# A change to a kernel

A Trainium2 kernel in Tile. Each change is traced through the code before it is run; then its result is given, and at the end why.

## The inputs

From the reference program:

~~~python
D_MODEL = 1024
BATCH = 1
SEQ = 1024
DEPTH = 1
D_MIX = D_MODEL
D_RWKV = D_MIX // 2
D_CONV = D_MIX - D_RWKV
HEAD_DIM = 64
N_RWKV_HEADS = D_RWKV // HEAD_DIM
N_CONV_GROUPS = D_CONV // HEAD_DIM
W_LORA = 32
A_LORA = 32
V_LORA = 32
G_LORA = 96
CONV_WIDTH = 31
FFN_CONV_WIDTH = 3
D_FF = 2816
GLU_COLS = 2 * D_CONV
RWKV_COLS = 3 * D_RWKV + W_LORA + A_LORA + G_LORA
COLS_FIRST = GLU_COLS + RWKV_COLS
COLS_REST = COLS_FIRST + V_LORA
RMS_EPS = 1e-6
LN_EPS = 1e-5
GN_EPS = 64e-5
kernel_name = "rwkv7_conformer_hymba_convffn_trunk"
_drawn_inputs = setup_inputs
def setup_inputs(seed: int = 0) -> dict:
    key = jax.random.key(seed)
    ks = iter(jax.random.split(key, 40))
    f32 = jnp.float32
    def nrm(shape, scale):
        return jax.random.normal(next(ks), shape, f32) * scale
    def unif(shape, lo, hi):
        return jax.random.uniform(next(ks), shape, f32, lo, hi)
    L, Lr = DEPTH, DEPTH - 1
    return {
        "x": nrm((BATCH, SEQ, D_MODEL), 1.0),
        "w_in_first": nrm((D_MODEL, COLS_FIRST), D_MODEL ** -0.5),
        "mu_first": unif((RWKV_COLS,), 0.0, 1.0),
        "w_in_rest": nrm((Lr, D_MODEL, COLS_REST), D_MODEL ** -0.5),
        "mu_rest": unif((Lr, RWKV_COLS + V_LORA), 0.0, 1.0),
        "vres_v0": nrm((Lr, D_RWKV), 0.5),
        "vres_up": nrm((Lr, V_LORA, D_RWKV), 0.1),
        "decay_w0": unif((L, D_RWKV), -6.0, 1.0),
        "decay_up": nrm((L, W_LORA, D_RWKV), 0.1),
        "iclr_a0": nrm((L, D_RWKV), 0.5),
        "iclr_up": nrm((L, A_LORA, D_RWKV), 0.1),
        "gate_up": nrm((L, G_LORA, D_RWKV), G_LORA ** -0.5),
        "k_k": 0.85 + nrm((L, D_RWKV), 0.05),
        "k_a": 1.0 + nrm((L, D_RWKV), 0.05),
        "r_k": nrm((L, N_RWKV_HEADS, HEAD_DIM), 0.1),
        "lnx_g": 1.0 + nrm((L, D_RWKV), 0.05),
        "lnx_b": nrm((L, D_RWKV), 0.01),
        "cconv_w": nrm((L, CONV_WIDTH, D_CONV), CONV_WIDTH ** -0.5),
        "cconv_b": nrm((L, D_CONV), 0.01),
        "cln_g": 1.0 + nrm((L, D_CONV), 0.05),
        "cln_b": nrm((L, D_CONV), 0.01),
        "w_out": nrm((L, D_MIX, D_MODEL), D_MIX ** -0.5),
        "norm_pre_mix": 1.0 + nrm((L, D_MODEL), 0.05),
        "norm_post_mix": 1.0 + nrm((L, D_MODEL), 0.05),
        "norm_pre_ffn": 1.0 + nrm((L, D_MODEL), 0.05),
        "norm_post_ffn": 1.0 + nrm((L, D_MODEL), 0.05),
        "ffn_up": nrm((L, D_MODEL, 2 * D_FF), D_MODEL ** -0.5),
        "ffn_conv_w": nrm((L, FFN_CONV_WIDTH, 2 * D_FF), FFN_CONV_WIDTH ** -0.5),
        "ffn_conv_b": nrm((L, 2 * D_FF), 0.01),
        "ffn_down": nrm((L, D_FF, D_MODEL), D_FF ** -0.5),
    }
def setup_inputs(seed=0):
    import zlib
    import numpy as np
    out = dict(_drawn_inputs(seed))
    spreads = {}
    factors = {'decay_up': 3.732, 'lnx_b': 8.0, 'cconv_b': 4.803, 'cln_b': 8.0, 'ffn_conv_b': 7.022}
    for name, (base, spread) in spreads.items():
        noise = np.random.default_rng([zlib.crc32(name.encode()), seed]).standard_normal(out[name].shape)
        drawn = base * np.exp(spread * noise) if base else spread * noise
        out[name] = __import__('jax').numpy.asarray(drawn.astype(out[name].dtype))
    for name, factor in factors.items():
        out[name] = (out[name] * factor).astype(out[name].dtype)
    return out
~~~

## The kernel

This version passes the check below.

~~~python
import math
from contextlib import ExitStack
import numpy as np
import concourse.bacc as bacc
import concourse.bass as bass
import concourse.mybir as mybir
import concourse.tile as tile
from concourse.bass_utils import run_bass_kernel_spmd
F32 = mybir.dt.float32
F32R = mybir.dt.float32r
AF = mybir.ActivationFunctionType
ALU = mybir.AluOpType
AX = mybir.AxisListType
PSUM = bass.MemoryType.PSUM
DRAM = bass.MemoryType.DRAM
P = 128
SEQ = 1024
D = 1024
KT = D // P
HALF = 512
QUARTER = 256
CH = 64
NCH = QUARTER // CH
NH = 8
D_RWKV = 512
D_CONV = 512
W_LORA = 32
A_LORA = 32
G_LORA = 96
CONV_W = 31
D_FF = 2816
FT = D_FF // P
GLU = 2 * D_CONV
RMS_EPS = 1e-6
LN_EPS = 1e-5
GN_EPS = 64e-5
DECAY = math.exp(-0.5)
POOL_TAPS = 9
PARAMS = [
    ("mu_r", 4), ("mu_k", 4), ("mu_v", 4), ("mu_wa", 1), ("mu_g", 1),
    ("k_k", 4), ("k_a", 4), ("r_k", 4), ("lnx_g", 4), ("lnx_b", 4),
    ("w0", 4), ("a0", 4), ("cb", 4), ("cln_g", 4), ("cln_b", 4),
    ("pre_mix", 8), ("pre_ffn", 8), ("cw", 4 * CONV_W),
    ("fw", 3 * 2 * FT), ("fb", 2 * FT),
]
POFF = {}
_o = 0
for _n, _c in PARAMS:
    POFF[_n] = _o
    _o += _c
NPAR = _o
CONSTS = [("ident", 128), ("blk", 128), ("strict", 64), ("incl", 64), ("scan", 512)]
COFF = {}
_o = 0
for _n, _c in CONSTS:
    COFF[_n] = (_o, _o + _c)
    _o += _c
NCONST = _o
def constants():
    c = np.zeros((P, NCONST), np.float32)
    def put(name, v):
        c[:, COFF[name][0]:COFF[name][1]] = v
    i = np.arange(P)
    put("ident", np.eye(P))
    put("blk", (i[:, None] // 64) == (i[None, :] // 64))
    t = np.arange(CH)
    put("strict", (i[:, None] % CH) < t[None, :])
    put("incl", (i[:, None] % CH) <= t[None, :])
    put("scan", (np.arange(512) % CH != 0)[None, :])
    return c
class Trunk:
    def __init__(self, ctx, tc, a, taps=None):
        self.ctx, self.tc, self.nc, self.a = ctx, tc, tc.nc, a
        self.taps = taps or {}
        self.n = 0
    def nm(self, s):
        self.n += 1
        return f"{s}_{self.n}"
    def tap(self, name, ap):
        if name in self.taps:
            self.nc.sync.dma_start(self.taps[name], ap)
    def bank(self):
        return self.psum.tile([P, 512], F32, tag="ps", name=self.nm("ps"))
    def s2(self, shape, dt=F32):
        return self.s2p.tile(shape, dt, tag="s2", name=self.nm("s2"))
    def s4(self, shape, dt=F32):
        return self.s4p.tile(shape, dt, tag="s4", name=self.nm("s4"))
    def par(self, name, j, n=P):
        c = POFF[name] + j
        return self.params[:n, c:c + 1]
    def con(self, name):
        return self.const[:, COFF[name][0]:COFF[name][1]]
    def mm(self, out, lhsT, rhs, start=True, stop=True, skip=False):
        return self.nc.tensor.matmul(out, lhsT, rhs, start=start, stop=stop, skip_group_check=skip)
    def transpose(self, out, in_, n=P):
        self.nc.tensor.transpose(out, in_, self.con("ident")[:n, :n])
    def rstd(self, out, ssum, scale, eps):
        n = out.shape[1]
        v = self.small.tile([P, 8], F32, tag="sm", name=self.nm("var"))
        self.nc.vector.tensor_scalar(v[:, :n], ssum, scale, eps, ALU.mult, ALU.add)
        self.nc.gpsimd.tensor_tensor(out, v[:, :n], self.mhalf[:, :n], ALU.pow)
    def split(self, hi, lo, src):
        self.nc.scalar.copy(hi, src)
        self.nc.vector.tensor_tensor(lo, src, hi.bitcast(F32), ALU.subtract)
    def weight(self, src, shape):
        with self.tc.high_priority():
            raw = self.wp.tile(shape, F32, tag="wr", name=self.nm("wr"))
            self.nc.sync.dma_start(raw, src)
            hi = self.wp.tile(shape, F32R, tag="wh", name=self.nm("wh"))
            lo = self.wp.tile(shape, F32R, tag="wl", name=self.nm("wl"))
            self.split(hi, lo, raw)
        return hi, lo
    def setup(self):
        nc, tc, ctx, a = self.nc, self.tc, self.ctx, self.a
        pool = lambda name, **kw: ctx.enter_context(tc.tile_pool(name=name, bufs=1, **kw))
        self.cp = pool("const")
        self.psum = ctx.enter_context(tc.tile_pool(name="psum", bufs=8, space=PSUM))
        self.small = ctx.enter_context(tc.tile_pool(name="small", bufs=12))
        self.wp = ctx.enter_context(tc.tile_pool(name="wp", bufs=3))
        self.hp = ctx.enter_context(tc.tile_pool(name="hp", bufs=2 * KT))
        self.dp = pool("dram", space=DRAM)
        cp = self.cp
        self.params = cp.tile([P, NPAR], F32, name="params")
        nc.sync.dma_start(self.params, a["params"])
        self.const = cp.tile([P, NCONST], F32, name="const")
        nc.sync.dma_start(self.const, a["consts"])
        self.mhalf = cp.tile([P, 8], F32, name="mhalf")
        nc.gpsimd.memset(self.mhalf, -0.5)
        self.mixd = self.dp.tile([SEQ, D], F32, name="mixd")
        self.x1d = self.dp.tile([SEQ, D], F32, name="x1d")
        self.ssq = cp.tile([P, 8, 2], F32, name="ssq")
    def setup_mixer(self, ctx):
        nc, tc, a = self.nc, self.tc, self.a
        pool = lambda name, bufs=1: ctx.enter_context(tc.tile_pool(name=name, bufs=bufs))
        cp = pool("mconst")
        self.s2p = pool("s2p", 16)
        self.s4p = pool("s4p", 8)
        self.rkvp = pool("rkvp", 6)
        self.cvp = pool("cvp", 4)
        self.m1 = pool("m1", 1)
        self.lora = cp.tile([P, 2, D_RWKV], F32, name="lora")
        nc.sync.dma_start(self.lora, a["lora"])
        n = POFF["k_k"]
        self.omu = cp.tile([P, n], F32, name="omu")
        nc.vector.tensor_scalar(self.omu, self.params[:, :n], -1.0, 1.0, ALU.mult, ALU.add)
        ka = POFF["k_a"]
        self.nka = cp.tile([P, 4], F32, name="nka")
        nc.vector.tensor_scalar(self.nka, self.params[:, ka:ka + 4], -1.0, 1.0, ALU.mult, ALU.add)
        self.blkrk = cp.tile([P, 4, P], F32, name="blkrk")
        for p in range(4):
            nc.vector.tensor_scalar(self.blkrk[:, p], self.con("blk"), self.par("r_k", p), None, ALU.mult)
        self.carry = cp.tile([P, n], F32, name="carry")
        self.ccarry = cp.tile([P, 4, CONV_W - 1], F32, name="ccarry")
    def rows_to_channels(self, rows, gname):
        nc = self.nc
        res = []
        for k in range(KT):
            ps = self.bank()
            for t in range(4):
                self.transpose(ps[:, t * P:(t + 1) * P], rows[t][:, k * P:(k + 1) * P])
            hi = self.hp.tile([P, HALF], F32R, tag="h", name=self.nm("hi"))
            lo = self.hp.tile([P, HALF], F32R, tag="h", name=self.nm("lo"))
            g = self.par(gname, k)
            nc.scalar.activation(hi, ps, AF.Copy, scale=g)
            nc.vector.scalar_tensor_tensor(lo, ps, g, hi.bitcast(F32), ALU.mult, ALU.subtract)
            res.append((hi, lo))
        return res
    def norm_in(self, h):
        nc = self.nc
        rows = []
        for t in range(4):
            x = self.s4([P, D])
            nc.sync.dma_start(x, self.a["x"][h * HALF + t * P:h * HALF + (t + 1) * P, :])
            junk = self.s4([P, D])
            ss = self.small.tile([P, 2], F32, tag="sm", name=self.nm("ss"))
            nc.scalar.activation(junk, x, AF.Square, accum_out=ss[:, 0:1])
            self.rstd(ss[:, 1:2], ss[:, 0:1], 1.0 / D, RMS_EPS)
            nc.scalar.activation(x, x, AF.Copy, scale=ss[:, 1:2])
            rows.append(x)
        return self.rows_to_channels(rows, "pre_mix")
    def project(self, src, m, hs):
        ps = self.bank()
        for j in range(2):
            wh, wl = self.weight(src[j], [P, 4, m])
            for kk in range(4):
                hi, lo = hs[4 * j + kk]
                first, last = j == 0 and kk == 0, j == 1 and kk == 3
                self.mm(ps[:m], wh[:, kk], hi, start=first, stop=False)
                self.mm(ps[:m], wh[:, kk], lo, start=False, stop=False)
                self.mm(ps[:m], wl[:, kk], hi, start=False, stop=last)
        return ps
    def shift(self, ps, out, mu, h, n=P):
        nc = self.nc
        m = self.params[:n, mu:mu + 1]
        with self.tc.high_priority():
            nc.scalar.activation(out, ps[:n], AF.Copy, scale=self.omu[:n, mu:mu + 1])
            if h == 1:
                nc.vector.scalar_tensor_tensor(
                    out[:, 0:1], self.carry[:n, mu:mu + 1], m, out[:, 0:1], ALU.mult, ALU.add)
            else:
                nc.vector.tensor_copy(self.carry[:n, mu:mu + 1], ps[:n, HALF - 1:HALF])
            nc.vector.scalar_tensor_tensor(
                out[:, 1:], ps[:n, :HALF - 1], m, out[:, 1:], ALU.mult, ALU.add)
    def w_in(self, h, hs):
        nc, a = self.nc, self.a
        st = {}
        def lora():
            ps = self.project(a["w_wa"], 64, hs)
            wa = self.m1.tile([64, HALF], F32, tag="wa", name=self.nm("wa"))
            self.shift(ps, wa, POFF["mu_wa"], h, 64)
            nc.scalar.activation(wa[:W_LORA], wa[:W_LORA], AF.Tanh)
            st["wa"] = wa
            ps = self.project(a["w_g"], G_LORA, hs)
            g = self.m1.tile([G_LORA, HALF], F32, tag="gd", name=self.nm("gd"))
            self.shift(ps, g, POFF["mu_g"], h, G_LORA)
            nc.scalar.activation(g, g, AF.Sigmoid)
            st["g"] = g
        def rkv(pp):
            for j, name in enumerate("rkv"):
                t = self.rkvp.tile([P, 2, HALF], F32, tag="rkv", name=self.nm(name))
                for l in range(2):
                    i = 4 * j + 2 * pp + l
                    ps = self.project(a["w_in"][i], P, hs)
                    self.shift(ps, t[:, l], POFF["mu_r"] + i, h)
                st[name, pp] = t
        def glu(i):
            ps2 = self.project(a["w_in"][16 + i], P, hs)
            sg = self.s2([P, HALF])
            with self.tc.high_priority():
                nc.scalar.activation(sg, ps2, AF.Sigmoid)
            ps1 = self.project(a["w_in"][12 + i], P, hs)
            c = self.cvp.tile([P, CONV_W - 1 + HALF], F32, tag="c", name=self.nm("c"))
            if h == 0:
                nc.gpsimd.memset(c[:, :CONV_W - 1], 0.0)
            else:
                nc.gpsimd.tensor_copy(c[:, :CONV_W - 1], self.ccarry[:, i])
            with self.tc.high_priority():
                nc.vector.tensor_tensor(c[:, CONV_W - 1:], ps1, sg, ALU.mult)
            if h == 0:
                nc.gpsimd.tensor_copy(self.ccarry[:, i], c[:, HALF:])
            st["c", i] = c
        if h == 0:
            lora()
            rkv(0)
            rkv(1)
        for i in range(4):
            glu(i)
        if h == 1:
            lora()
            rkv(0)
            rkv(1)
        return st
    def conv(self, st):
        nc = self.nc
        co = self.m1.tile([P, 4, HALF], F32, tag="co", name=self.nm("co"))
        for i in range(4):
            c = st["c", i]
            w = lambda j: self.par("cw", i * CONV_W + j)
            acc, tmp = self.s2([P, HALF]), self.s2([P, HALF])
            nc.gpsimd.tensor_scalar(acc, c[:, :HALF], w(0), self.par("cb", i), ALU.mult, ALU.add)
            for j in range(1, POOL_TAPS):
                nc.gpsimd.tensor_scalar(tmp, c[:, j:j + HALF], w(j), None, ALU.mult)
                nc.gpsimd.tensor_tensor(acc, acc, tmp, ALU.add)
            nc.scalar.activation(co[:, i], c[:, POOL_TAPS:POOL_TAPS + HALF], AF.Copy, scale=w(POOL_TAPS))
            for j in range(POOL_TAPS + 1, CONV_W):
                nc.vector.scalar_tensor_tensor(co[:, i], c[:, j:j + HALF], w(j), co[:, i], ALU.mult, ALU.add)
            nc.vector.tensor_tensor(co[:, i], co[:, i], acc, ALU.add)
        for t in range(4):
            sl = slice(t * P, (t + 1) * P)
            ps = self.bank()
            for i in range(4):
                self.transpose(ps[:, i * P:(i + 1) * P], co[:, i, sl])
            bs = self.small.tile([P, 6], F32, tag="sm", name=self.nm("bs"))
            nc.vector.bn_stats(bs, ps)
            mv = self.small.tile([P, 4], F32, tag="sm", name=self.nm("mv"))
            nc.vector.bn_aggr(mv[:, 0:2], bs)
            self.rstd(mv[:, 2:3], mv[:, 1:2], 1.0, LN_EPS)
            xn = self.s2([P, D_CONV])
            nc.vector.tensor_scalar(xn, ps, mv[:, 0:1], mv[:, 2:3], ALU.subtract, ALU.mult)
            ps = self.bank()
            for i in range(4):
                self.transpose(ps[:, i * P:(i + 1) * P], xn[:, i * P:(i + 1) * P])
            for i in range(4):
                nc.scalar.activation(co[:, i, sl], ps[:, i * P:(i + 1) * P], AF.Silu,
                                     bias=self.par("cln_b", i), scale=self.par("cln_g", i))
        return co
    def wkv(self, q, st, mixr):
        nc = self.nc
        off = (q % 2) * QUARTER
        tok = slice(off, off + QUARTER)
        NU = NCH * NH
        AR, BK, E = [], [], []
        Lq = self.m1.tile([P, NU, CH], F32, tag="L", name=self.nm("L"))
        RT = self.m1.tile([P, NU, CH], F32, tag="RT", name=self.nm("RT"))
        GE = self.small.tile([P, NCH, NH], F32, tag="GE", bufs=2, name=self.nm("GE"))
        Ar = [self.s2([P, NH, CH]) for _ in range(NCH)]
        gg = self.s4([P, 4, QUARTER])
        bvg = self.s4([P, 4, QUARTER])
        w3 = lambda t: t.rearrange("p l (c t) -> p l c t", c=NCH)
        nc.gpsimd.memset(RT[32:64, :, 0:32], 0.0)
        sgs, aas = [], []
        for pp in range(2):
            wf, av = self.bank(), self.bank()
            sg, aa = self.s2([P, 2, QUARTER]), self.s2([P, 2, QUARTER])
            for l in range(2):
                p = 2 * pp + l
                cs = slice(p * P, (p + 1) * P)
                so = slice(l * QUARTER, (l + 1) * QUARTER)
                self.mm(wf[:, so], self.lora[:W_LORA, 0, cs], st["wa"][:W_LORA, tok])
                self.mm(av[:, so], self.lora[W_LORA:64, 0, cs], st["wa"][W_LORA:, tok])
                nc.scalar.activation(sg[:, l], wf[:, so], AF.Sigmoid, bias=self.par("w0", p))
                nc.scalar.activation(aa[:, l], av[:, so], AF.Sigmoid, bias=self.par("a0", p))
            sgs.append(sg)
            aas.append(aa)
        for pp in range(2):
            r, k, v = (st[n, pp][:, :, tok] for n in "rkv")
            sg, aa = sgs[pp], aas[pp]
            flat = lambda t: t.rearrange("p l t -> p (l t)")
            cs = self.s2([P, 2, QUARTER])
            nc.vector.tensor_tensor_scan(flat(cs), self.con("scan"), flat(sg), 0.0, ALU.mult, ALU.add)
            e, ei = self.s2([P, 2, QUARTER]), self.s2([P, 2, QUARTER])
            nc.scalar.activation(e, cs, AF.Exp, scale=-DECAY)
            nc.scalar.activation(ei, cs, AF.Exp, scale=DECAY)
            kk, sq = self.s2([P, 2, QUARTER]), self.s2([P, 2, QUARTER])
            ss = self.bank()
            for l in range(2):
                p = 2 * pp + l
                nc.scalar.activation(kk[:, l], k[:, l], AF.Copy, scale=self.par("k_k", p))
                nc.scalar.activation(sq[:, l], k[:, l], AF.Square, scale=self.par("k_k", p))
            self.mm(ss, self.con("blk"), flat(sq))
            nc.vector.tensor_scalar(flat(sq), ss, 1e-24, None, ALU.max)
            nc.scalar.activation(sq, sq, AF.Ln)
            nc.scalar.activation(sq, sq, AF.Exp, scale=-0.5)
            nc.vector.tensor_tensor(kk, kk, sq, ALU.mult)
            ar = self.s4([P, 2, NCH, 2, CH])
            bk = self.s4([P, 2, NCH, 2, CH])
            nc.vector.tensor_tensor(ar[:, :, :, 0, 1:], w3(kk)[:, :, :, 1:], w3(e)[:, :, :, :CH - 1], ALU.mult)
            nc.gpsimd.tensor_copy(ar[:, :, :, 0, 0:1], w3(kk)[:, :, :, 0:1])
            nc.vector.tensor_tensor(ar[:, :, :, 1, :], w3(r), w3(e), ALU.mult)
            nc.vector.scalar_tensor_tensor(flat(kk), flat(kk), -1.0, flat(aa), ALU.mult, ALU.mult)
            nc.vector.tensor_tensor(bk[:, :, :, 1, :], w3(kk), w3(ei), ALU.mult)
            for l in range(2):
                p = 2 * pp + l
                nc.scalar.activation(aa[:, l], aa[:, l], AF.Identity,
                                     bias=self.nka[:, p:p + 1], scale=self.par("k_a", p))
            nc.vector.tensor_tensor(aa, aa, k, ALU.mult)
            nc.vector.tensor_tensor(bk[:, :, :, 0, :], w3(aa), w3(ei), ALU.mult)
            nc.vector.tensor_tensor(sg, r, aa, ALU.mult)
            bo, gp = self.bank(), self.bank()
            for l in range(2):
                p = 2 * pp + l
                so = slice(l * QUARTER, (l + 1) * QUARTER)
                self.mm(bo[:, so], self.blkrk[:, p], sg[:, l])
                self.mm(gp[:, so], self.lora[:G_LORA, 1, p * P:(p + 1) * P], st["g"][:, tok])
            nc.vector.tensor_tensor(sq, bo.rearrange("p (l t) -> p l t", l=2), v, ALU.mult)
            for l in range(2):
                p = 2 * pp + l
                so = slice(l * QUARTER, (l + 1) * QUARTER)
                nc.scalar.activation(gg[:, p], gp[:, so], AF.Copy, scale=self.par("lnx_g", p))
                nc.vector.scalar_tensor_tensor(bvg[:, p], sq[:, l], self.par("lnx_b", p), gp[:, so], ALU.add, ALU.mult)
            for hd in range(2):
                nc.scalar.copy(GE[64:128, :, 4 * pp + hd:4 * pp + hd + 3:2],
                               w3(e)[64 * hd:64 * hd + 64, :, :, CH - 1].rearrange("p l c -> p c l"))
            AR.append(ar)
            BK.append(bk)
            E.append(e)
        self.tap(f"ar{q}", AR[0])
        self.tap(f"bk{q}", BK[0])
        for c in range(NCH):
            for hd in range(2):
                hp = slice(64 * hd, 64 * hd + 64)
                ps = self.bank()
                for p in range(4):
                    self.mm(ps[:, p * P:(p + 1) * P],
                            BK[p // 2][hp, p % 2, c].rearrange("p a t -> p (a t)"),
                            AR[p // 2][hp, p % 2, c].rearrange("p a t -> p (a t)"))
                pv = ps.rearrange("p (u a t) -> p u a t", u=4, a=2)
                us = slice(c * NH + hd, (c + 1) * NH, 2)
                bc = lambda m, s: self.con(m)[s].unsqueeze(1).broadcast_to([s.stop - s.start, 4, CH])
                nc.scalar.copy(Lq[64:128, us], pv[64:128, :, 0])
                nc.vector.tensor_tensor(Lq[0:64, us], pv[0:64, :, 0], bc("strict", slice(0, 64)), ALU.mult)
                nc.vector.tensor_tensor(Ar[c][:, hd::2], pv[:, :, 1], bc("incl", slice(0, P)), ALU.mult)
        for pp in range(2):
            bv = BK[pp].rearrange("p l c a t -> p (l c) (a t)")
            ge = E[pp].rearrange("p l (c t) -> p (l c) t", c=NCH)[:, :, CH - 1:CH]
            nc.vector.tensor_tensor(bv, bv, ge.broadcast_to([P, 2 * NCH, 2 * CH]), ALU.mult)
        Dq = self.s4([P, 32, 32])
        TP = self.s4([P, NU, 32])
        for b in range(2):
            s = slice(64 + 32 * b, 96 + 32 * b)
            nc.vector.transpose(Dq[s], Lq[s, :, 32 * b:32 * b + 32].rearrange("p u t -> p t u"))
        dv = Dq[64:128]
        nc.gpsimd.affine_select(dv, dv, pattern=[[1, 32], [-1, 32]], compare_op=ALU.is_gt, fill=0.0,
                                base=0, channel_multiplier=0)
        nc.gpsimd.memset(dv.rearrange("p i j -> p (i j)")[:, ::33], 1.0)
        for j in range(1, 31):
            n = 31 - j
            tmp = self.small.tile([P, 256], F32, tag="sub", bufs=2, name=self.nm("sub"))
            tv = tmp[64:128, :n * j].rearrange("p (i c) -> p i c", i=n)
            nc.vector.tensor_tensor(tv, dv[:, j + 1:, j:j + 1].broadcast_to([64, n, j]),
                                    dv[:, j:j + 1, :j].broadcast_to([64, n, j]), ALU.mult)
            nc.vector.tensor_tensor(dv[:, j + 1:, :j], dv[:, j + 1:, :j], tv, ALU.add)
        for b in range(2):
            s = slice(64 + 32 * b, 96 + 32 * b)
            o = slice(32 * b, 32 * b + 32)
            nc.vector.transpose(RT[o, :, o].rearrange("p u i -> p i u"), Dq[s])
        nc.vector.transpose(TP[64:96].rearrange("p u j -> p j u"), Dq[64:96].rearrange("p i j -> p j i"))
        for hf in range(2):
            ps = self.bank()
            for u in range(16):
                g = 16 * hf + u
                self.mm(ps[32:64, u * 32:(u + 1) * 32], Lq[64:96, g, 32:64], TP[64:96, g])
            nc.scalar.copy(TP[32:64, 16 * hf:16 * hf + 16], ps[32:64].rearrange("p (u t) -> p u t", u=16))
            ps = self.bank()
            for u in range(16):
                g = 16 * hf + u
                self.mm(ps[0:32, u * 32:(u + 1) * 32], TP[32:64, g], RT[32:64, g, 32:64])
            nc.scalar.copy(RT[0:32, 16 * hf:16 * hf + 16, 32:64], ps[0:32].rearrange("p (u t) -> p u t", u=16))
        lv = Lq.rearrange("p (c q l d) t -> p q d l c t", c=NCH, q=2, l=2)
        rv = RT.rearrange("p (c q l d) t -> p q d l c t", c=NCH, q=2, l=2)
        for pp in range(2):
            for hd in range(2):
                hp = slice(64 * hd, 64 * hd + 64)
                nc.scalar.copy(lv[64:128, pp, hd], AR[pp][hp, :, :, 0])
                nc.scalar.copy(rv[64:128, pp, hd], AR[pp][hp, :, :, 1])
        self.tap(f"L{q}", Lq)
        self.tap(f"RT{q}", RT)
        for c in range(NCH):
            R = self.R
            self.R = self.s2([P, NH, CH])
            ps = self.bank()
            for p in range(4):
                self.transpose(ps[0:64, p * P:(p + 1) * P],
                               st["v", p // 2][:, p % 2, off + c * CH:off + (c + 1) * CH])
            nc.scalar.copy(R[0:64], ps[0:64].rearrange("p (h t) -> p h t", h=NH))
            BT = self.s2([P, NH, CH])
            ps = self.bank()
            for p in range(4):
                self.transpose(ps[:, p * P:(p + 1) * P],
                               BK[p // 2][:, p % 2, c].rearrange("p a t -> p (a t)"))
            nc.scalar.copy(BT, ps.rearrange("p (h t) -> p h t", h=NH))
            if c % 2 == 0:
                Y = self.bank()
            yr = slice(64 * (c % 2), 64 * (c % 2) + 64)
            first = None
            for g in range(2):
                hs = range(4 * g, 4 * g + 4)
                gs = slice(4 * g, 4 * g + 4)
                xs = self.bank()
                for h in hs:
                    self.mm(xs[0:64, (h % 4) * CH:(h % 4 + 1) * CH], Lq[:, c * NH + h], R[:, h])
                for h in hs:
                    i = self.mm(Y[yr, h * CH:(h + 1) * CH], RT[64:128, c * NH + h], R[64:128, h],
                                start=first is None, stop=False, skip=True)
                    if first is None:
                        first = i
                    else:
                        self.tc.add_manual_dep(
                            i.ins, first.ins.name,
                            mybir.DependencyInfo(mybir.DependencyClass.NoSync, mybir.DependencyReason.DATA),
                            reason="the bank's first matmul clears it")
                X = self.s1.tile([64, 4, CH], F32, tag="X", bufs=2, name=self.nm("X"))
                xv = lambda s, o: xs[s, o:o + 256].rearrange("p (h t) -> p h t", h=4)
                nc.scalar.copy(X, xv(slice(0, 64), 0))
                GS = self.s1.tile([P, 4, CH], F32, tag="GS", bufs=2, name=self.nm("GS"))
                nc.vector.tensor_tensor(GS[64:128], R[64:128, gs],
                                        GE[64:128, c, gs].unsqueeze(2).broadcast_to([64, 4, CH]), ALU.mult)
                for h in hs:
                    self.mm(xs[64:128, (h % 4) * CH:(h % 4 + 1) * CH], RT[0:64, c * NH + h], X[:, h % 4])
                nc.scalar.copy(R[64:128, gs], xv(slice(64, 128), 0))
                for h in hs:
                    self.mm(xs[64:128, 256 + (h % 4) * CH:256 + (h % 4 + 1) * CH], BT[:, h], R[:, h])
                nc.vector.tensor_tensor(self.R[64:128, gs], xv(slice(64, 128), 256), GS[64:128], ALU.add)
                for h in hs:
                    self.mm(Y[yr, h * CH:(h + 1) * CH], Ar[c][:, h], R[:, h], start=False, stop=True, skip=True)
            if c % 2 == 0:
                continue
            y = self.s2([P, NH, CH])
            y2 = self.s2([P, NH, CH])
            nc.scalar.copy(y, Y.rearrange("p (h t) -> p h t", h=NH))
            self.tap(f"y{q}_{c}", y)
            s = self.small.tile([P, 3, NH], F32, tag="gn", name=self.nm("gn"), bufs=3)
            bc = lambda t: t.unsqueeze(2).broadcast_to([P, NH, CH])
            nc.vector.tensor_reduce(s[:, 0], y, AX.X, ALU.add)
            nc.vector.tensor_scalar(s[:, 0], s[:, 0], -1.0 / CH, None, ALU.mult)
            nc.vector.tensor_tensor(y, y, bc(s[:, 0]), ALU.add)
            nc.scalar.activation(y2, y, AF.Square)
            nc.vector.tensor_reduce(s[:, 1], y2, AX.X, ALU.add)
            self.rstd(s[:, 2], s[:, 1], 1.0 / CH, GN_EPS)
            nc.vector.tensor_tensor(y, y, bc(s[:, 2]), ALU.mult)
            ps = self.bank()
            yv = y.rearrange("p h t -> p (h t)")
            for p in range(4):
                self.transpose(ps[:, p * P:(p + 1) * P], yv[:, p * P:(p + 1) * P])
            qs = slice((c // 2) * P, (c // 2 + 1) * P)
            ms = mixr[:, :, off + (c // 2) * P:off + (c // 2 + 1) * P]
            nc.vector.tensor_tensor(ms, ps.rearrange("p (a t) -> p a t", a=4), gg[:, :, qs], ALU.mult)
            nc.vector.tensor_tensor(ms, ms, bvg[:, :, qs], ALU.add)
    def rows_project(self, acts, src, nk, evac):
        for ch in range(2):
            pss = [self.bank() for _ in range(4)]
            for k in range(nk):
                wh, wl = self.weight(src[ch, k], [P, 512])
                hi, lo = acts[k]
                for t in range(4):
                    s = slice(t * P, (t + 1) * P)
                    self.mm(pss[t], hi[:, s], wh, start=k == 0, stop=False)
                    self.mm(pss[t], hi[:, s], wl, start=False, stop=False)
                    self.mm(pss[t], lo[:, s], wh, start=False, stop=k == nk - 1)
            for t in range(4):
                evac(t, ch, pss[t])
    def w_out(self, h, mixr, co):
        nc = self.nc
        acts = []
        for k in range(KT):
            src = mixr[:, k] if k < 4 else co[:, k - 4]
            hi = self.hp.tile([P, HALF], F32R, tag="h", name=self.nm("mhi"))
            lo = self.hp.tile([P, HALF], F32R, tag="h", name=self.nm("mlo"))
            self.split(hi, lo, src)
            acts.append((hi, lo))
        def evac(t, ch, ps):
            o = self.s2([P, 512])
            junk = self.s2([P, 512])
            tt = 4 * h + t
            with self.tc.high_priority():
                nc.vector.tensor_copy(o, ps)
                nc.scalar.activation(junk, ps, AF.Square, accum_out=self.ssq[:, tt, ch:ch + 1])
            nc.sync.dma_start(self.mixd[tt * P:(tt + 1) * P, ch * 512:(ch + 1) * 512], o)
        self.rows_project(acts, self.a["w_out"], KT, evac)
    def setup_ffn(self, ctx):
        nc, tc = self.nc, self.tc
        pool = lambda name, bufs=1: ctx.enter_context(tc.tile_pool(name=name, bufs=bufs))
        cp = pool("fconst")
        self.rowp = pool("rowp", 5)
        self.ap = pool("actp", 2 * FT)
        self.hbp = pool("hbp", 4)
        self.f2p = pool("f2p", 5)
        self.gpost = []
        for n in ("post_mix", "post_ffn"):
            g = cp.tile([P, D], F32, name=n)
            nc.sync.dma_start(g, self.a[n].broadcast_to([P, D]))
            self.gpost.append(g)
        self.fcarry = cp.tile([P, 2 * FT, 2], F32, name="fcarry")
        self.fss = cp.tile([P, 8, 2], F32, name="fss")
    def row(self):
        return self.rowp.tile([P, D], F32, tag="row", name=self.nm("row"))
    def norm_ffn(self, h):
        nc = self.nc
        rows = []
        for t in range(4):
            tt = 4 * h + t
            rs = slice(tt * P, (tt + 1) * P)
            m, x = self.row(), self.row()
            nc.sync.dma_start(m, self.mixd[rs])
            nc.sync.dma_start(x, self.a["x"][rs])
            s = self.small.tile([P, 4], F32, tag="sm", name=self.nm("ss"))
            nc.vector.tensor_tensor(s[:, 0:1], self.ssq[:, tt, 0:1], self.ssq[:, tt, 1:2], ALU.add)
            self.rstd(s[:, 1:2], s[:, 0:1], 1.0 / D, RMS_EPS)
            nc.vector.scalar_tensor_tensor(m, m, s[:, 1:2], self.gpost[0], ALU.mult, ALU.mult)
            nc.vector.tensor_tensor(x, x, m, ALU.add)
            nc.sync.dma_start(self.x1d[rs], x)
            nc.scalar.activation(m, x, AF.Square, accum_out=s[:, 2:3])
            self.rstd(s[:, 3:4], s[:, 2:3], 1.0 / D, RMS_EPS)
            nc.scalar.activation(x, x, AF.Copy, scale=s[:, 3:4])
            rows.append(x)
        return self.rows_to_channels(rows, "pre_ffn")
    def ffn_up(self, h, hs):
        nc, a = self.nc, self.a
        acts = []
        for i in range(FT):
            accs = []
            for br in range(2):
                ch = br * FT + i
                ps = self.project(a["ffn_up"][ch], P, hs)
                hb = self.hbp.tile([P, 2 + HALF], F32, tag="hb", name=self.nm("hb"))
                with self.tc.high_priority():
                    nc.scalar.copy(hb[:, 2:], ps)
                if h == 0:
                    nc.gpsimd.memset(hb[:, :2], 0.0)
                    nc.gpsimd.tensor_copy(self.fcarry[:, ch], hb[:, HALF:])
                else:
                    nc.gpsimd.tensor_copy(hb[:, :2], self.fcarry[:, ch])
                acc = self.f2p.tile([P, HALF], F32, tag="f2", name=self.nm("acc"))
                w = lambda j: self.par("fw", j * 2 * FT + ch)
                if br == 0:
                    nc.vector.tensor_scalar(acc, hb[:, :HALF], w(0), self.par("fb", ch), ALU.mult, ALU.add)
                    for j in (1, 2):
                        nc.vector.scalar_tensor_tensor(acc, hb[:, j:j + HALF], w(j), acc, ALU.mult, ALU.add)
                else:
                    tmp = self.f2p.tile([P, HALF], F32, tag="f2", name=self.nm("tmp"))
                    nc.gpsimd.tensor_scalar(acc, hb[:, :HALF], w(0), self.par("fb", ch), ALU.mult, ALU.add)
                    for j in (1, 2):
                        nc.gpsimd.tensor_scalar(tmp, hb[:, j:j + HALF], w(j), None, ALU.mult)
                        nc.gpsimd.tensor_tensor(acc, acc, tmp, ALU.add)
                accs.append(acc)
            nc.scalar.activation(accs[0], accs[0], AF.Gelu_apprx_tanh)
            nc.vector.tensor_tensor(accs[0], accs[0], accs[1], ALU.mult)
            hi = self.ap.tile([P, HALF], F32R, tag="act", name=self.nm("ahi"))
            lo = self.ap.tile([P, HALF], F32R, tag="act", name=self.nm("alo"))
            self.split(hi, lo, accs[0])
            acts.append((hi, lo))
        return acts
    def ffn_down(self, h, acts):
        nc = self.nc
        rows = [None] * 4
        def evac(t, ch, ps):
            tt = 4 * h + t
            rs = slice(tt * P, (tt + 1) * P)
            if ch == 0:
                rows[t] = self.row()
            f = rows[t]
            cs = slice(ch * 512, (ch + 1) * 512)
            junk = self.f2p.tile([P, 512], F32, tag="f2", name=self.nm("junk"))
            with self.tc.high_priority():
                nc.vector.tensor_copy(f[:, cs], ps)
                nc.scalar.activation(junk, ps, AF.Square, accum_out=self.fss[:, tt, ch:ch + 1])
            if ch == 0:
                return
            s = self.small.tile([P, 2], F32, tag="sm", name=self.nm("ss"))
            nc.vector.tensor_tensor(s[:, 0:1], self.fss[:, tt, 0:1], self.fss[:, tt, 1:2], ALU.add)
            self.rstd(s[:, 1:2], s[:, 0:1], 1.0 / D, RMS_EPS)
            x = self.row()
            nc.sync.dma_start(x, self.x1d[rs])
            nc.vector.scalar_tensor_tensor(f, f, s[:, 1:2], self.gpost[1], ALU.mult, ALU.mult)
            nc.vector.tensor_tensor(x, x, f, ALU.add)
            nc.sync.dma_start(self.a["out"][rs], x)
        self.rows_project(acts, self.a["ffn_down"], FT, evac)
    def run(self):
        nc = self.nc
        self.setup()
        with ExitStack() as ctx:
            self.setup_mixer(ctx)
            self.s1 = self.small
            self.R = self.s2([P, NH, CH])
            nc.vector.memset(self.R[64:128], 0.0)
            sts, mixes, cos = [], [], []
            hs = self.norm_in(0)
            for h in range(2):
                sts.append(self.w_in(h, hs))
                if h == 0:
                    hs = self.norm_in(1)
                mixr = self.m1.tile([P, 4, HALF], F32, tag="mixr", name=self.nm("mixr"))
                for q in (2 * h, 2 * h + 1):
                    self.wkv(q, sts[h], mixr)
                co = self.conv(sts[h])
                self.tap(f"mixr{h}", mixr)
                self.tap(f"co{h}", co)
                mixes.append(mixr)
                cos.append(co)
                if h == 1:
                    self.w_out(0, mixes[0], cos[0])
                    self.w_out(1, mixes[1], cos[1])
        with ExitStack() as ctx:
            self.setup_ffn(ctx)
            for h in range(2):
                hs = self.norm_ffn(h)
                acts = self.ffn_up(h, hs)
                self.ffn_down(h, acts)
def pack(ins):
    f = lambda n: np.asarray(ins[n], np.float32)
    out = {}
    out["x"] = f("x").reshape(SEQ, D)
    w = f("w_in_first")
    def kmajor(cols):
        m = cols.shape[1]
        return np.ascontiguousarray(cols.reshape(2, 4, P, m).transpose(0, 2, 1, 3))
    q0 = GLU
    starts = [q0 + i * P for i in range(12)] + [i * P for i in range(8)]
    out["w_in"] = np.stack([kmajor(w[:, s:s + P]) for s in starts])
    o3 = q0 + 3 * D_RWKV
    out["w_wa"] = kmajor(w[:, o3:o3 + W_LORA + A_LORA])
    out["w_g"] = kmajor(w[:, o3 + W_LORA + A_LORA:])
    lora = np.zeros((P, 2, D_RWKV), np.float32)
    lora[:W_LORA, 0] = f("decay_up")[0]
    lora[W_LORA:W_LORA + A_LORA, 0] = f("iclr_up")[0]
    lora[:G_LORA, 1] = f("gate_up")[0]
    out["lora"] = lora
    def rows(m, nk):
        return np.ascontiguousarray(m.reshape(nk, P, 2, 512).transpose(2, 0, 1, 3))
    out["w_out"] = rows(f("w_out")[0], KT)
    out["ffn_down"] = rows(f("ffn_down")[0], FT)
    up = f("ffn_up")[0]
    out["ffn_up"] = np.ascontiguousarray(up.reshape(2, 4, P, 2 * FT, P).transpose(3, 0, 2, 1, 4))
    mu = f("mu_first")
    def pad(v):
        r = np.zeros(P, np.float32)
        r[:v.size] = v
        return r
    o = 3 * D_RWKV
    vals = {
        "mu_r": mu[:512], "mu_k": mu[512:1024], "mu_v": mu[1024:1536],
        "mu_wa": pad(mu[o:o + 64]), "mu_g": pad(mu[o + 64:]),
        "k_k": f("k_k")[0], "k_a": f("k_a")[0], "r_k": f("r_k")[0].reshape(-1),
        "lnx_g": f("lnx_g")[0], "lnx_b": f("lnx_b")[0], "w0": f("decay_w0")[0], "a0": f("iclr_a0")[0],
        "cb": f("cconv_b")[0], "cln_g": f("cln_g")[0], "cln_b": f("cln_b")[0],
        "pre_mix": f("norm_pre_mix")[0], "pre_ffn": f("norm_pre_ffn")[0],
        "cw": f("cconv_w")[0].reshape(CONV_W, 4, P).transpose(1, 0, 2).reshape(-1),
        "fw": f("ffn_conv_w")[0].reshape(-1), "fb": f("ffn_conv_b")[0],
    }
    out["params"] = np.ascontiguousarray(
        np.concatenate([vals[n].reshape(c, P) for n, c in PARAMS]).T)
    out["consts"] = constants()
    out["post_mix"] = f("norm_post_mix")
    out["post_ffn"] = f("norm_post_ffn")
    return out
def build(nc, arrays, taps=()):
    a = {n: nc.dram_tensor(n, v.shape, F32, kind="ExternalInput").ap() for n, v in arrays.items()}
    a["out"] = nc.dram_tensor("out", (SEQ, D), F32, kind="ExternalOutput").ap()
    tp = {n: nc.dram_tensor(n, s, F32, kind="ExternalOutput").ap() for n, s in taps}
    with tile.TileContext(nc) as tc, ExitStack() as ctx:
        Trunk(ctx, tc, a, tp).run()
def kernel(**inputs):
    arrays = pack(inputs)
    nc = bacc.Bacc("TRN2", target_bir_lowering=False, num_devices=1)
    build(nc, arrays)
    res = run_bass_kernel_spmd(nc, [arrays], core_ids=[0])
    return np.asarray(res.results[0]["out"]).reshape(np.shape(inputs["x"]))
~~~

## The check

Each version is built for the chip and then run in the instruction-level simulator with its race detector on. The run must end, and the outputs must be finite and agree with the reference within bounds. A version can fail by a data race, a semaphore race, a deadlock, NaN or inf, wrong values, a read of memory that it has not written, or a refusal by the build. The simulator fills memory that was never written with NaN and refuses most reads of bytes that still belong to an earlier tile. Tile gives a tile its slot at its first write; tiles of one tag take their slots in the order in which the code first writes them, while other ready work may be reordered; a deadlock over slots is found when the kernel is built.

## Change 1, to the kernel above

~~~diff
--- before.py
+++ after.py
@@ -116,7 +116,7 @@
         self.cp = pool("const")
         self.psum = ctx.enter_context(tc.tile_pool(name="psum", bufs=8, space=PSUM))
         self.small = ctx.enter_context(tc.tile_pool(name="small", bufs=12))
-        self.wp = ctx.enter_context(tc.tile_pool(name="wp", bufs=3))
+        self.wp = ctx.enter_context(tc.tile_pool(name="wp", bufs=6))
         self.hp = ctx.enter_context(tc.tile_pool(name="hp", bufs=2 * KT))
         self.dp = pool("dram", space=DRAM)
         cp = self.cp
@@ -133,10 +133,10 @@
         nc, tc, a = self.nc, self.tc, self.a
         pool = lambda name, bufs=1: ctx.enter_context(tc.tile_pool(name=name, bufs=bufs))
         cp = pool("mconst")
-        self.s2p = pool("s2p", 16)
+        self.s2p = pool("s2p", 12)
         self.s4p = pool("s4p", 8)
         self.rkvp = pool("rkvp", 6)
-        self.cvp = pool("cvp", 4)
+        self.cvp = pool("cvp", 3)
         self.m1 = pool("m1", 1)
         self.lora = cp.tile([P, 2, D_RWKV], F32, name="lora")
         nc.sync.dma_start(self.lora, a["lora"])
@@ -531,8 +531,8 @@
         nc, tc = self.nc, self.tc
         pool = lambda name, bufs=1: ctx.enter_context(tc.tile_pool(name=name, bufs=bufs))
         cp = pool("fconst")
-        self.rowp = pool("rowp", 5)
-        self.ap = pool("actp", 2 * FT)
+        self.rowp = pool("rowp", 4)
+        self.ap = pool("actp", 2 * FT - 6)
         self.hbp = pool("hbp", 4)
         self.f2p = pool("f2p", 5)
         self.gpost = []
~~~

### Trace

1. The diff, in order.
 - `wp` 3→6: tags `wr`, `wh`, `wl`, whole program.
 - `s2p` 16→12: tag `s2`, mixer.
 - `cvp` 4→3: tag `c`, mixer.
 - `rowp` 5→4: tag `row`, FFN.
 - `actp` 44→38: tag `act`, FFN.

2. `wp`. Each tile is `[P, 4, 128]` or `[P, 512]` F32, 2048 B per partition. Three tags with 6 slots take 36864 B, up 18432. This is large enough to require a space sum.

3. Bytes held throughout.
 - `const`: params 370 columns, 1480 padded to 1504; const 896 columns, 3584; mhalf 32; ssq 64. Sum 5184.
 - `small`: sm 12×32=384, GE 2×128=256, X 2048, GS 2048, sub 2×1024=2048, gn 3×96=288. Sum 7072.
 - `wp` 36864, `hp` 16×2048=32768.
 - Total 81888.

4. Bytes of the mixer pools.
 - `mconst`: lora 4096, omu 64, nka 32, blkrk 2048, carry 64, ccarry 480. Sum 6784.
 - `s2p` 12×2048=24576; `s4p` 8×4096=32768; `rkvp` 6×4096=24576; `cvp` 542×4=2168, padded 2176, ×3=6528.
 - `m1`: wa 2048, gd 2048, co, L, RT and mixr 8192 each. Sum 36864.
 - Total 132096. With step 3: 213984 B.
 The Trainium skill's SBUF page gives 224 KiB active less 16 KiB descriptor scratch, about 208 KiB = 212992 B. The sum is 992 B above. Before the change it was 213984−18432+8192+2176=205920, which fits. Padding accounts for well under 992 B here (24+8+16+8+24), so removing it does not rescue the sum.

5. `s2p` at 12: does `wkv` need more at once? Held R, sg and aa for two pairs (4), then cs, e, ei, kk, sq: 10. A stalled `glu(3)` sg makes 11. In the chunk loop: R, new R, BT, four Ar, y, y2, and that sg: 10. Twelve slots suffice.

6. `cvp` at 3: the fourth `c` of a half waits for `c` 0, whose last reader is in `conv`, later in the code. `wkv` does not read `c`; `glu(3)` holds one bank and one s2 slot meanwhile. Seven banks remain, and `conv` for i=0 reads only `st["c", 0]`, so it can be scheduled and frees the slot. No cycle.

7. `actp` at 38: acts 19, 20 and 21 lack slots until acts 0 to 2 are released by the ch=1 pass. ch=0 holds 4 banks and up to 3 weight slots for k=19..21; ch=1 takes the other 4 banks and the 3 other weight slots for k=0..2. That frees 6 `act` tiles, exactly the three missing pairs. `f2p` at i=21 holds two waiting accs plus acc, acc, tmp: 5 of 5. Tight but open.

8. `rowp` at 4, `norm_ffn`: at t=3, x0, x1, x2 and m3 fill the slots and x3 needs one. Row 0's eight transposes can go to eight banks before row 3 exists, which frees x0. This is passable when all banks are free.

9. `rowp` at 4, `ffn_down`: `rows[t] = self.row()` at ch=0 is written by `nc.vector.tensor_copy(f[:, cs], ps)` for t=0..3, filling all 4 slots. At ch=1, t=0, `x = self.row()` is first written by the load of `self.x1d[rs]` and needs a fifth. Each f is released only after `nc.vector.tensor_tensor(x, x, f, ALU.add)`, which needs its own x; the first x follows all four f tiles in the tag's order. Nothing else frees a `row` slot. This is a cycle on every schedule, provided the build gets that far. With 5 slots x0 had a place.

10. FFN space: 81888 + fconst 8608 + rowp 16384 + actp 38×2048=77824 + hbp 4×2080=8320 + f2p 10240 = 203264 B. It fits.

11. Ranking. Two faults are firm: the mixer pools exceed the usable partition by 992 B, and `ffn_down` closes a slot cycle. The mixer pools are laid out before the FFN's rows matter, and a layout without space ends the build before slots can be traded. The uncertain point is the exact limit: should it be about 1 KiB looser than 208 KiB, the row deadlock would be the outcome. The forecast is a refusal for lack of SBUF space, with deadlock next.

Verdict before the run: the build refuses it (chance of passing: 2 in 100).

### Result

The version was refused by the build.

~~~text
ValueError: Not enough space for pool "m1" with 36 kb per partition, max_allocated=0 in MemoryType.SB. There was 34.875 kb per partition left
  Pool allocated at kernel.py:134
  line 715, in kernel: build(nc, arrays)
  line 710, in build: with tile.TileContext(nc) as tc, ExitStack() as ctx:
~~~

## Trying a fix

Step 4 found the space fault: `m1` asks for 36 kb and 34.875 kb are left, so 1152 B are missing, against its 992 B. `wp` at 6 overdrew the partition. Step 9 found the row cycle behind it. One fewer slot per weight tag frees 6144 B, and `rowp` needs its fifth slot.

~~~diff
--- before.py
+++ after.py
@@ -117,5 +117,5 @@
         self.psum = ctx.enter_context(tc.tile_pool(name="psum", bufs=8, space=PSUM))
         self.small = ctx.enter_context(tc.tile_pool(name="small", bufs=12))
-        self.wp = ctx.enter_context(tc.tile_pool(name="wp", bufs=6))
+        self.wp = ctx.enter_context(tc.tile_pool(name="wp", bufs=5))
         self.hp = ctx.enter_context(tc.tile_pool(name="hp", bufs=2 * KT))
         self.dp = pool("dram", space=DRAM)
@@ -532,5 +532,5 @@
         pool = lambda name, bufs=1: ctx.enter_context(tc.tile_pool(name=name, bufs=bufs))
         cp = pool("fconst")
-        self.rowp = pool("rowp", 4)
+        self.rowp = pool("rowp", 5)
         self.ap = pool("actp", 2 * FT - 6)
         self.hbp = pool("hbp", 4)
~~~

With 40.875 kb left, `m1` fits, and the FFN total becomes 201216 B. Five rows hold four `f` tiles and one `x`. With 38 `act` slots, three weight slots may wait for acts 19 to 21, while two serve the second column pass in turn, on the other four banks. `s2p` at 12 covers the counted peak of 11. The risk is a scheduling cycle through the stalled fourth `c`, or through `f2p` with no spare slot. Chance of passing: 77 in 100.

The patched version passed the check.

The run confirms that both phases fit with `wp` at 5 and that `s2p` at 12, `cvp` at 3 and `actp` at 38 close no slot cycle there; the patched version was not run on a chip. The patch cures the space fault, giving up one of three added slots per weight tag and the `rowp` cut. That four rows would deadlock rests on the code, since no run tested that hunk alone.

## Why change 1 failed

A pool is laid out only if it fits beside every pool still open at that point. The rule comes from the message: the whole of `m1` is asked for at once.

Before the change, the sum of step 4 left several KiB spare in the mixer phase. Change 1 added 18432 B there and returned 8192 + 2176 = 10368 B; the cuts to `rowp` and `actp` fall in a later `ExitStack`.

On a chip. The build refuses this version, so no program exists and nothing reaches a chip.

The trace in hindsight. The forecast was right, and steps 2 to 4 decided it. Step 4's "992 B above" is false, and step 11 repeats it: the shortfall is 36864 − 35712 = 1152 B. With the tile sum of step 4, the usable total implied is 212832 B, 160 B under the skill's approximate 208 KiB. The message does not say where those 160 B go. Step 2 is false on the shapes and the dtype of the tiles: `lora` also asks `project` for weights of `[P, 4, 64]` and `[P, 4, 96]`, and `hi` and `lo` in `weight` are F32R. Its 36864 B holds, since a slot has the size of the largest tile of its tag.

The refusal settles step 11's doubt about a looser limit. Steps 8 and 9, with `rowp` at 4, were not run.

The patched version passed with the counts of steps 5 to 7, except that `wp` had 5 slots. Step 7 then has two spare weight slots for the ch=1 pass instead of three. Step 6 leaves out that `conv` also needs the single `co` slot in the second half.

To carry over. When a pool open for the whole program grows, add up the bytes separately for each phase that it spans. Cuts to pools opened in a later phase give nothing back to an earlier one.
